# A change to a kernel

A Trainium2 kernel in Tile. Each change is traced through the code before it is run; then its result is given, and at the end why.

## The inputs

From the reference program:

~~~python
D_MODEL = 2048
BATCH = 1
SEQ = 512
DEPTH = 1
ROPE_THETA = 500000.0
EPS = 1e-6
A_GROUPS = 8
A_GROUP_DIM = 128
A_WIDTH = A_GROUPS * A_GROUP_DIM
CHUNK = 128
B_HEADS = 8
B_KV_HEADS = 2
B_HEAD_DIM = 128
B_WIDTH = B_HEADS * B_HEAD_DIM
IDX_HEADS = 16
IDX_DIM = 64
TOPK_MAX = 256
Q_BLOCK = 128
M_HEADS = 4
M_HEAD_DIM = 256
M_WIDTH = M_HEADS * M_HEAD_DIM
MEM_LEN = 256
SPLIT_SIZES = (
    A_WIDTH, A_WIDTH, A_WIDTH,
    B_WIDTH, B_KV_HEADS * B_HEAD_DIM, B_KV_HEADS * B_HEAD_DIM,
    B_WIDTH,
    IDX_HEADS * IDX_DIM, IDX_DIM, IDX_HEADS,
    M_WIDTH, M_WIDTH,
    D_MODEL, D_MODEL, D_MODEL,
)
D_IN = sum(SPLIT_SIZES)
SPLIT_OFFSETS = tuple(int(o) for o in np.cumsum(SPLIT_SIZES)[:-1])
kernel_name = 'hybrid_gmlp_dsa_memxattn_gated_block'
_first_inputs = setup_inputs
_narrow_inputs = setup_inputs
~~~

The reference program's inputs, by name, type and shape:

~~~text
x: float32 [1, 512, 2048]
mem: float32 [1, 256, 2048]
positions: int32 [1, 512]
norm_gain: float32 [1, 2048]
w_in: float32 [1, 2048, 14928]
gmlp_ln_gain: float32 [1, 1024]
gmlp_ln_bias: float32 [1, 1024]
spatial_w: float32 [1, 8, 128, 128]
spatial_b: float32 [1, 8, 128]
w_branch_a: float32 [1, 1024, 2048]
q_norm_gain: float32 [1, 128]
k_norm_gain: float32 [1, 128]
idx_k_ln_gain: float32 [1, 64]
idx_k_ln_bias: float32 [1, 64]
w_branch_b: float32 [1, 1024, 2048]
mem_norm_gain: float32 [1, 2048]
w_mem_kv: float32 [1, 2048, 2048]
mem_q_norm_gain: float32 [1, 256]
mem_k_norm_gain: float32 [1, 256]
w_branch_m: float32 [1, 1024, 2048]
w_out: float32 [1, 2048, 2048]
~~~

## The kernel

This version passes the check below.

~~~python
from collections import deque
from contextlib import ExitStack
import concourse.bass as bass
import concourse.tile as tile
from concourse import mybir
from concourse.masks import make_identity
from concourse._compat import with_exitstack
F32 = mybir.dt.float32
F32R = mybir.dt.float32r
BF16 = mybir.dt.bfloat16
I32 = mybir.dt.int32
AF = mybir.ActivationFunctionType
OP = mybir.AluOpType
AX = mybir.AxisListType
P = 128
D = 2048
T = 512
NT = T // P
KT = D // P
MEM = 256
EPS = 1e-6
TOPK = 128
FILL = -3.0e38
NEG = -1.0e30
O_AU, O_AV, O_AZ = 0, 1024, 2048
O_BQ, O_BK = 3072, 4096
O_BZ = 4608
O_IQ, O_IK = 5632, 6656
O_MQ, O_MZ = 6736, 7760
O_GA, O_GB, O_GM = 8784, 10832, 12880
D_IN = 14928
INV_FREQ = [
    1.0, 0.44036659598350525, 0.1939227432012558, 0.08539710193872452,
    0.03760603070259094, 0.016560440883040428, 0.007292664609849453, 0.0032114461064338684,
    0.0014142135623842478, 0.0006227724370546639, 0.00027424818836152554, 0.00012076973507646471,
    5.3182957344688475e-05, 2.34199997066753e-05, 1.0313385246263351e-05, 4.541670477919979e-06,
]
@with_exitstack
def hybrid_block(ctx: ExitStack, tc: tile.TileContext, a, out):
    nc = tc.nc
    V, S, G, PE, SP = nc.vector, nc.scalar, nc.gpsimd, nc.tensor, nc.sync
    pool = lambda name, bufs, **k: ctx.enter_context(tc.tile_pool(name=name, bufs=bufs, **k))
    const = pool("const", 1)
    hpool = pool("hpool", 1)
    ypool = pool("ypool", 1)
    wpool = pool("wpool", 3)
    big = pool("big", 7)
    mid = pool("mid", 4)
    tiny = pool("tiny", 4)
    ps_acc = pool("ps_acc", 4, space=bass.MemoryType.PSUM)
    ps_aux = pool("ps_aux", 4, space=bass.MemoryType.PSUM)
    dram = pool("dram", 1, space=bass.MemoryType.DRAM)
    def big8(shape, dt=F32):
        return big.tile(shape, dt, tag="b8", name="b8", padded_shape=[P, 2048] if len(shape) == 2 else None)
    def mid2(shape, dt=F32):
        return mid.tile(shape, dt, tag="s2", name="s2")
    def acc_bank():
        return ps_acc.tile([P, 512], F32, tag="acc", name="acc")
    def aux_bank():
        return ps_aux.tile([P, 512], F32, tag="aux", name="aux")
    tasks = deque()
    def submit(gen):
        tasks.append(gen)
        return gen
    credit = [0]
    def pump(budget):
        credit[0] += budget
        while credit[0] > 0 and tasks:
            try:
                credit[0] -= next(tasks[0])
            except StopIteration:
                tasks.popleft()
        if not tasks:
            credit[0] = 0
    def finish(gen):
        while gen in tasks:
            credit[0] = 0
            pump(1)
    ident = const.tile([P, P], F32, name="ident")
    make_identity(nc, ident)
    def row_bcast(name, src, n, eng=G):
        t = const.tile([P, n], F32, name=name)
        eng.dma_start(t, src.partition_broadcast(P) if src.ndim == 1 else src.to_broadcast([P, n]))
        return t
    CK = 2
    def split(hi, lo, src):
        S.copy(hi, src)
        V.tensor_tensor(lo, src, hi.bitcast(F32), op=OP.subtract)
    def chunks(w, c0, width, ktiles, with_load=None):
        wv = w.rearrange("(k p) c -> p k c", p=P)
        for k0 in range(0, ktiles, CK):
            raw = wpool.tile([P, CK, 512], F32, tag="raw", name="raw")
            if with_load:
                with_load(k0)
            for kk in range(CK) if with_load and k0 == 0 else (slice(0, CK),):
                k = k0 + kk if kk in range(CK) else slice(k0, k0 + CK)
                SP.dma_start(raw[:, kk, :width], wv[:, k, c0:c0 + width])
            for kk in range(CK):
                hi = wpool.tile([P, 512], F32R, tag="whi", name="whi", bufs=4)
                lo = wpool.tile([P, 512], F32R, tag="wlo", name="wlo", bufs=4)
                split(hi[:, :width], lo[:, :width], raw[:, kk, :width])
                yield k0 + kk, hi, lo
    def three(ps, lh, ll, rh, rl, first, last):
        PE.matmul(ps, lhsT=lh, rhs=rh, start=first, stop=False)
        PE.matmul(ps, lhsT=lh, rhs=rl, start=False, stop=False)
        PE.matmul(ps, lhsT=ll, rhs=rh, start=False, stop=last)
    def token_major(w, c0, act, ktiles, toks, width=512, budget=1900, make=None, with_load=None):
        ah, al = act
        ps = [acc_bank() for _ in toks]
        for k, hi, lo in chunks(w, c0, width, ktiles, with_load):
            if make:
                make(k)
            for i, t in enumerate(toks):
                ts = slice(t * P, (t + 1) * P)
                three(ps[i][:, :width], ah[:, k, ts], al[:, k, ts], hi[:, :width], lo[:, :width],
                      k == 0, k == ktiles - 1)
            pump(budget)
        return ps
    def feature_major(w, c0, act, ktiles, width=512, budget=1900):
        ah, al = act
        fs = [(f, min(P, width - f)) for f in range(0, width, P)]
        ps = [acc_bank() for _ in fs]
        for k, hi, lo in chunks(w, c0, width, ktiles):
            for i, (f, m) in enumerate(fs):
                PE.matmul(ps[i][:m], lhsT=hi[:, f:f + m], rhs=ah[:, k, :], start=(k == 0), stop=False)
                PE.matmul(ps[i][:m], lhsT=hi[:, f:f + m], rhs=al[:, k, :], start=False, stop=False)
                PE.matmul(ps[i][:m], lhsT=lo[:, f:f + m], rhs=ah[:, k, :], start=False, stop=(k == ktiles - 1))
            pump(budget)
        return ps
    def staggered(items, *stages):
        states = [list(it) for it in items]
        for i in range(len(states) + len(stages) - 1):
            for n in (0, *range(len(stages) - 1, 0, -1)):
                if 0 <= i - n < len(states):
                    yield stages[n](*states[i - n])
    def rstd(sums, n, scale, wide=False):
        if wide:
            t, r, u = mid2([P, n]), mid2([P, n]), mid2([P, n])
        else:
            t, r, u = (tiny.tile([P, n], F32, name=m, bufs=2) for m in ("rs_t", "rs_r", "rs_u"))
        V.tensor_scalar(t, sums, scale, EPS, op0=OP.mult, op1=OP.add)
        S.activation(u, t, AF.Sqrt)
        V.reciprocal(r, u)
        V.tensor_tensor(u, r, r, op=OP.mult)
        V.tensor_tensor(u, u, t, op=OP.mult)
        V.tensor_scalar(u, u, -0.5, 1.5, op0=OP.mult, op1=OP.add)
        V.tensor_tensor(r, r, u, op=OP.mult)
        return r
    mTh = ypool.tile([P, KT, MEM], F32R, tag="yh", name="mTh")
    mTl = ypool.tile([P, KT, MEM], F32R, tag="yl", name="mTl")
    hTh = hpool.tile([P, KT, T], F32R, tag="hh", name="hTh")
    hTl = hpool.tile([P, KT, T], F32R, tag="hl", name="hTl")
    hT = (hTh, hTl)
    w_in = a["w_in"]
    ones = const.tile([P, P], F32, name="ones")
    V.memset(ones, 1.0)
    mem_g = const.tile([P, KT], F32, name="mem_g")
    S.dma_start(mem_g, a["mem_norm_gain"])
    x_g = const.tile([P, KT], F32, name="x_g")
    S.dma_start(x_g, a["norm_gain"])
    score_all = const.tile([P, 9 * P], F32, name="score")
    mem_sq = score_all[:, :MEM]
    G.memset(mem_sq, 0.0)
    mem_raw = [big8([P, KT // 2, MEM]) for _ in range(2)]
    def mem_load(k):
        SP.dma_start(mem_raw[k // 8][:, k % 8:k % 8 + CK, :], a["mem"][:, k:k + CK, :])
    def mem_tile(k):
        m = mem_raw[k // 8][:, k % 8, :]
        S.activation(mTh[:, k, :], m, AF.Copy, scale=mem_g[:, k:k + 1])
        V.scalar_tensor_tensor(mTl[:, k, :], m, mem_g[:, k:k + 1], mTh[:, k, :].bitcast(F32),
                               op0=OP.mult, op1=OP.subtract)
        sq = mid2([P, MEM])
        G.tensor_tensor(sq, m, m, op=OP.mult)
        G.tensor_tensor(mem_sq, mem_sq, sq, op=OP.add)
    x_rb = []
    xs = []
    x_sum = []
    def x_squares():
        xs.extend(big8([P, 4, T]) for _ in range(4))
        acc = mid2([P, T])
        x_sum.append(acc)
        for k in range(KT):
            x = xs[k // 4][:, k % 4, :]
            if k % 2 == 0:
                SP.dma_start(xs[k // 4][:, k % 4:k % 4 + 2, :], a["xT"][:, k:k + 2, :])
            sq = mid2([P, T]) if k else acc
            V.tensor_tensor(sq, x, x, op=OP.mult)
            if k:
                V.tensor_tensor(acc, acc, sq, op=OP.add)
            yield 1200
    def x_scale():
        ss = aux_bank()
        PE.matmul(ss, lhsT=ones, rhs=x_sum[0], start=True, stop=True)
        x_rb.append(rstd(ss, T, 1.0 / D, wide=True))
    def x_tile(k):
        x = xs[k // 4][:, k % 4, :]
        V.scalar_tensor_tensor(x, x, x_g[:, k:k + 1], x_rb[0], op0=OP.mult, op1=OP.mult)
        split(hTh[:, k, :], hTl[:, k, :], x)
    inv = const.tile([P, 16], F32, name="inv")
    cc = const.tile([P, NT, 32], F32, name="cc")
    sn = const.tile([P, NT, 32], F32, name="sn")
    cc8 = const.tile([P, NT, 16], F32, name="cc8")
    sn8 = const.tile([P, NT, 16], F32, name="sn8")
    def rope_tables():
        import numpy as np
        for i, f in enumerate(INV_FREQ):
            G.memset(inv[:, i:i + 1], float(np.float32(f)))
        pos_i = const.tile([P, NT], I32, name="pos_i")
        SP.dma_start(pos_i, a["positions"].rearrange("b (t p) -> p (b t)", p=P), allow_slow_non_contiguous=True)
        pos = const.tile([P, NT], F32, name="pos")
        V.tensor_copy(pos, pos_i)
        ang = const.tile([P, NT, 16], F32, name="ang")
        kq = const.tile([P, NT, 16], F32, name="kq")
        V.tensor_tensor(ang, pos[:, :, None].to_broadcast([P, NT, 16]),
                        inv[:, None, :].to_broadcast([P, NT, 16]), op=OP.mult)
        for s in (20, 10, 0):
            whole = 2 * np.pi * 2.0 ** s
            c1 = np.floor(whole / 2.0 ** (s - 9)) * 2.0 ** (s - 9)
            c2 = np.floor((whole - c1) / 2.0 ** (s - 21)) * 2.0 ** (s - 21)
            c3 = whole - c1 - c2
            V.tensor_scalar(kq, ang, float(np.float32(1.0 / whole)), 12582912.0, op0=OP.mult, op1=OP.add)
            V.tensor_scalar(kq, kq, -12582912.0, None, op0=OP.add)
            for c in (c1, c2, c3):
                V.scalar_tensor_tensor(ang, kq, -float(c), ang, op0=OP.mult, op1=OP.add)
        V.tensor_scalar(ang, ang, 3.1415925, -3.1415925, op0=OP.min, op1=OP.max)
        S.activation(sn[:, :, 16:32], ang, AF.Sin)
        S.activation(kq, ang, AF.Sin, scale=0.5)
        yield 2500
        V.tensor_tensor(kq, kq, kq, op=OP.mult)
        V.tensor_scalar(cc[:, :, 0:16], kq, -2.0, 1.0, op0=OP.mult, op1=OP.add)
        V.tensor_copy(cc[:, :, 16:32], cc[:, :, 0:16])
        V.tensor_scalar(sn[:, :, 0:16], sn[:, :, 16:32], -1.0, None, op0=OP.mult)
        for d8, d in ((cc8, cc), (sn8, sn)):
            V.tensor_copy(d8.rearrange("p t (a i) -> p t a i", a=2),
                          d.rearrange("p t (a i two) -> p t a i two", a=2, two=2)[:, :, :, :, 0])
    def rope(q, c, s, half, toks):
        n, h = q.shape[1], q.shape[2]
        sh = [P, n, h, half]
        tmp = mid2([P, n, h, 2 * half])
        bc = lambda x, lo: x[:, toks, None, lo:lo + half].to_broadcast(sh)
        V.tensor_tensor(tmp[:, :, :, 0:half], q[:, :, :, half:2 * half], bc(s, 0), op=OP.mult)
        V.tensor_tensor(tmp[:, :, :, half:], q[:, :, :, 0:half], bc(s, half), op=OP.mult)
        for o in (0, half):
            V.tensor_tensor(q[:, :, :, o:o + half], q[:, :, :, o:o + half], bc(c, o), op=OP.mult)
        V.tensor_tensor(q[:, :, :, 0:2 * half], q[:, :, :, 0:2 * half], tmp, op=OP.add)
    def head_norm(q, gain):
        n, h, d = q.shape[1:]
        ss = tiny.tile([P, n * h], F32, name="hn_ss")
        for i in range(n):
            sq = mid2([P, h, d])
            S.activation(sq, q[:, i], AF.Square)
            V.tensor_reduce(ss[:, i * h:(i + 1) * h], sq, axis=AX.X, op=OP.add)
            yield 700
        r = rstd(ss, n * h, 1.0 / d)
        yield 800
        for i in range(n):
            V.tensor_tensor(q[:, i], q[:, i], r[:, i * h:(i + 1) * h, None].to_broadcast([P, h, d]), op=OP.mult)
            V.tensor_tensor(q[:, i], q[:, i], gain[:, None, :].to_broadcast([P, h, d]), op=OP.mult)
            yield 1200
    km = big8([P, 2, 1024])
    vm = big8([P, 2, 1024])
    mT = (mTh, mTl)
    w_kv = a["w_mem_kv"]
    mem_r = []
    def mem_scales():
        pt = aux_bank()
        for m in range(2):
            PE.matmul(pt[:, m:m + 1], lhsT=mem_sq[:, m * P:(m + 1) * P], rhs=ones[:, 0:1], start=True, stop=True)
        mem_r.append(rstd(pt[:, 0:2], 2, 1.0 / D))
        yield 500
    def mem_out(cg, ps):
        dst = km if cg < 2 else vm
        for m in range(2):
            S.activation(dst[:, m, (cg % 2) * 512:(cg % 2 + 1) * 512], ps[m], AF.Copy, scale=mem_r[0][:, m:m + 1])
        yield 100
    def late_scale(k):
        if k == 8:
            finish(x_sq)
            x_scale()
    for cg in range(4):
        ps = token_major(w_kv, cg * 512, mT, KT, (0, 1), budget=700, make={0: mem_tile, 3: late_scale}.get(cg),
                         with_load=None if cg else mem_load)
        if cg == 0:
            qg = row_bcast("qg", a["q_norm_gain"], P)
            kg = row_bcast("kg", a["k_norm_gain"], P)
            mqg = row_bcast("mqg", a["mem_q_norm_gain"], 256)
            mkg = row_bcast("mkg", a["mem_k_norm_gain"], 256)
            ikg = row_bcast("ikg", a["idx_k_ln_gain"], 64)
            ikb = row_bcast("ikb", a["idx_k_ln_bias"], 64)
            submit(mem_scales())
            submit(mem_out(cg, ps))
            x_sq = submit(x_squares())
        else:
            for _ in mem_out(cg, ps):
                pass
    kmT = big8([P, 8, MEM])
    def mem_keys():
        q = km.rearrange("p m (h d) -> p m h d", d=256)
        for m in range(2):
            yield from head_norm(q[:, m].rearrange("p (a h) d -> p a h d", a=2), mkg)
        for hd in range(0, 8, 2):
            pt = aux_bank().rearrange("p (a b) -> p a b", b=MEM)
            for j in range(2):
                for m in range(2):
                    PE.transpose(pt[:, j, m * P:(m + 1) * P], km[:, m, (hd + j) * P:(hd + j + 1) * P], ident)
            V.tensor_copy(kmT[:, hd:hd + 2, :], pt)
            yield 700
    ikh = const.tile([P, T], F32R, name="ikh")
    ikl = const.tile([P, T], F32R, name="ikl")
    iw = const.tile([P, NT, 16], F32, name="iw")
    bias_all = const.tile([P, 10 * P], BF16, name="bias")
    SC_AT = (None, 0, 2 * P, 5 * P)
    def packed(t, b, lead=0):
        o = 0 if b == 0 else SC_AT[b] + lead
        return t[:, o:o + (b + 1) * P]
    score = [None] + [packed(score_all, b) for b in range(1, NT)]
    bias = [packed(bias_all, b, P) for b in range(NT)]
    ik80 = mid2([80, T])
    def idx_keys():
        pt = aux_bank().rearrange("p (a b) -> p a b", b=P)
        for t in range(NT):
            PE.transpose(pt[:, t, :80], ik80[:, t * P:(t + 1) * P], ident[:80, :80])
        kx = mid2([P, NT, P])
        V.tensor_scalar(iw, pt[:, :, 64:80], 0.03125, None, op0=OP.mult)
        V.tensor_copy(kx[:, :, 0:64], pt[:, :, 0:64])
        yield 500
        x = kx[:, :, 0:64]
        st = tiny.tile([P, NT], F32, name="ik_s")
        sq = mid2([P, NT, 64])
        V.tensor_reduce(st, x, axis=AX.X, op=OP.add)
        V.tensor_scalar(st, st, 1.0 / 64, None, op0=OP.mult)
        V.tensor_tensor(x, x, st[:, :, None].to_broadcast([P, NT, 64]), op=OP.subtract)
        V.tensor_tensor(sq, x, x, op=OP.mult)
        V.tensor_reduce(st, sq, axis=AX.X, op=OP.add)
        yield 1300
        r = rstd(st, NT, 1.0 / 64)
        V.tensor_tensor(x, x, r[:, :, None].to_broadcast([P, NT, 64]), op=OP.mult)
        V.tensor_tensor(x, x, ikg[:, None, :].to_broadcast([P, NT, 64]), op=OP.mult)
        V.tensor_tensor(x, x, ikb[:, None, :].to_broadcast([P, NT, 64]), op=OP.add)
        rope(kx[:, :, None, 0:64], cc8, sn8, 8, slice(0, NT))
        V.tensor_copy(kx[:, :, 64:128], x)
        yield 2500
        pt = aux_bank()
        for t in range(NT):
            PE.transpose(pt[:, t * P:(t + 1) * P], kx[:, t, :], ident)
        split(ikh, ikl, pt)
        yield 600
    def idx_queries(g, q):
        rope(q.rearrange("p t (h d) -> p t h d", d=64), cc8, sn8, 8, slice(1, NT))
        yield 1500
        for half in range(2):
            qs = big8([P, 3, 4, 2, 64])
            src = q[:, :, half * 256:(half + 1) * 256].rearrange("p t (h d) -> p t h d", d=64)
            for t in range(3):
                S.copy(qs[:, t, :, 0, :].bitcast(F32R), src[:, t])
                V.tensor_tensor(qs[:, t, :, 1, :].bitcast(F32R), src[:, t], qs[:, t, :, 0, :], op=OP.subtract)
            yield 1200
            qT = big8([P, 4, 3 * P], F32R)
            for hh in range(4):
                pt = aux_bank()
                for t in range(3):
                    PE.transpose(pt[:, t * P:(t + 1) * P], qs[:, t, hh].rearrange("p a d -> p (a d)"), ident)
                V.tensor_copy(qT[:, hh, :], pt[:, :3 * P])
                yield 600
            for b in range(1, NT):
                n = (b + 1) * P
                sc = score[b]
                for hh in range(4):
                    h = g * 8 + half * 4 + hh
                    pl = aux_bank()
                    qb = qT[:, hh, (b - 1) * P:b * P]
                    PE.matmul(pl[:, :n], lhsT=qb, rhs=ikh[:, :n], start=True, stop=False)
                    PE.matmul(pl[:, :n], lhsT=qb, rhs=ikl[:, :n], start=False, stop=True)
                    rel = mid2([P, T])
                    S.activation(rel[:, :n], pl[:, :n], AF.Relu)
                    w = iw[:, b, h:h + 1]
                    if h == 0:
                        V.tensor_scalar(sc, rel[:, :n], w, None, op0=OP.mult)
                    else:
                        V.scalar_tensor_tensor(sc, rel[:, :n], w, sc, op0=OP.mult, op1=OP.add)
                    yield 600
    submit(rope_tables())
    for g in range(2):
        ps = token_major(w_in, O_IQ + g * 512, hT, KT, (1, 2, 3), make=None if g else x_tile, budget=1200 if g else 300)
        q = big8([P, 3, 512])
        for i in range(3):
            S.copy(q[:, i, :], ps[i])
        if g == 0:
            ik = feature_major(w_in, O_IK, hT, KT, width=80, budget=300)[0]
            S.copy(ik80, ik[:80])
            submit(idx_keys())
            mem_k = submit(mem_keys())
        submit(idx_queries(g, q))
    def causal(ap):
        G.affine_select(out=ap, in_=ap, pattern=[[-1, P]], compare_op=OP.is_ge, fill=NEG, base=0,
                        channel_multiplier=1)
    def top_k():
        G.memset(bias[0], 0.0)
        causal(bias[0])
        m8 = const.tile([P, 3, 8], F32, name="m8")
        for b in range(1, NT):
            d = score[b][:, b * P:(b + 1) * P]
            G.affine_select(out=d, in_=d, pattern=[[-1, P]], compare_op=OP.is_ge, fill=FILL, base=0,
                            channel_multiplier=1)
        yield 100
        for r in range(TOPK // 8):
            for b in range(1, NT):
                V.max(m8[:, b - 1, :], score[b])
                V.match_replace(score[b], m8[:, b - 1, :], score[b], FILL)
                yield 2.1 * P * (b + 1) + 150
        for b in range(1, NT):
            V.tensor_scalar(bias[b], score[b], FILL, NEG, op0=OP.not_equal, op1=OP.mult)
            causal(bias[b][:, b * P:(b + 1) * P])
            yield 500
    topk = submit(top_k())
    part = dram.tile([P, KT, T], F32, name="part")
    merged = {}
    def merge(w_branch, gcol, y, made, first, last):
        for cg in range(4):
            ps = feature_major(w_in, gcol + cg * 512, hT, KT)
            sg = big8([P, 4, T])
            for f in range(4):
                S.activation(sg[:, f, :], ps[f], AF.Sigmoid)
            finish(made)
            if not first:
                acc = big8([P, 4, T])
                G.dma_start(acc, part[:, cg * 4:cg * 4 + 4, :])
            ps = feature_major(w_branch, cg * 512, y, 8)
            for f in range(4):
                V.tensor_tensor(sg[:, f, :], sg[:, f, :], ps[f], op=OP.mult)
                if not first:
                    V.tensor_tensor(acc[:, f, :], acc[:, f, :], sg[:, f, :], op=OP.add)
            if last:
                merged[cg] = acc
            else:
                G.dma_start(part[:, cg * 4:cg * 4 + 4, :], sg if first else acc)
    def new_y():
        return (ypool.tile([P, 8, T], F32R, tag="yh", name="yh"), ypool.tile([P, 8, T], F32R, tag="yl", name="yl"))
    mem_qT = {}
    def mem_queries(g, q):
        yield from head_norm(q.rearrange("p t (h d) -> p t h d", d=256), mqg)
        qT = mem_qT[g] = big8([P, 4, T])
        for hd in range(4):
            pt = aux_bank()
            for t in range(NT):
                PE.transpose(pt[:, t * P:(t + 1) * P], q[:, t, hd * P:(hd + 1) * P], ident)
            S.copy(qT[:, hd, :], pt)
            yield 300
    def mem_attention(g, zs, y):
        qT = mem_qT[g]
        pT = big8([P, 4, T])
        sc = 256.0 ** -0.5
        prs = {}
        def weights(t):
            pl = aux_bank().rearrange("p (h m) -> p h m", m=MEM)
            for h in range(2):
                for dk in range(2):
                    PE.matmul(pl[:, h, :], lhsT=qT[:, 2 * h + dk, t * P:(t + 1) * P],
                              rhs=kmT[:, (2 * g + h) * 2 + dk, :], start=(dk == 0), stop=(dk == 1))
            st = tiny.tile([P, 3, 2], F32, name="ma_st")
            V.tensor_reduce(st[:, 0, :], pl, axis=AX.X, op=OP.max)
            V.tensor_scalar(st[:, 0, :], st[:, 0, :], -sc, None, op0=OP.mult)
            pr = prs[t] = mid2([P, 2, MEM])
            for h in range(2):
                S.activation(pr[:, h, :], pl[:, h, :], AF.Exp, bias=st[:, 0, h:h + 1], scale=sc,
                             accum_out=st[:, 1, h:h + 1])
            V.reciprocal(st[:, 2, :], st[:, 1, :])
            V.tensor_tensor(pr, pr, st[:, 2, :, None].to_broadcast([P, 2, MEM]), op=OP.mult)
            return 1400
        def turn(t):
            pr = prs.pop(t)
            pt = aux_bank().rearrange("p (a b) -> p a b", b=P)
            for j in range(4):
                PE.transpose(pt[:, j, :], pr[:, j // 2, (j % 2) * P:(j % 2 + 1) * P], ident)
            S.copy(pT[:, :, t * P:(t + 1) * P], pt)
            return 300
        yield from staggered([(t,) for t in range(NT)], weights, turn)
        for h in range(2):
            for dk in range(2):
                po = aux_bank()
                c = (2 * g + h) * 256 + dk * P
                for m in range(2):
                    PE.matmul(po, lhsT=vm[:, m, c:c + P], rhs=pT[:, 2 * h + m, :], start=(m == 0), stop=(m == 1))
                o = mid2([P, T])
                V.tensor_tensor(o, po, zs[:, 2 * h + dk, :], op=OP.mult)
                f = (2 * g + h) * 2 + dk
                split(y[0][:, f, :], y[1][:, f, :], o)
                yield 1300
    finish(mem_k)
    y = new_y()
    for g in range(2):
        ps = token_major(w_in, O_MQ + g * 512, hT, KT, range(NT))
        q = big8([P, NT, 512])
        for t in range(NT):
            S.copy(q[:, t, :], ps[t])
        submit(mem_queries(g, q))
        ps = feature_major(w_in, O_MZ + g * 512, hT, KT)
        zs = big8([P, 4, T])
        for f in range(4):
            S.activation(zs[:, f, :], ps[f], AF.Silu)
        last = submit(mem_attention(g, zs, y))
    merge(a["w_branch_m"], O_GM, y, last, True, False)
    ps = token_major(w_in, O_BK, hT, KT, range(NT))
    k_raw = big8([P, NT, 256])
    kTx = big8([P, 2, 2, T], F32R)
    vx = big8([P, 2, NT, 256], F32R)
    for t in range(NT):
        S.copy(k_raw[:, t, :], ps[t][:, 0:256])
        split(vx[:, 0, t, :], vx[:, 1, t, :], ps[t][:, 256:512])
    def turned(pair, src, c0):
        pt = aux_bank()
        for t in range(NT):
            PE.transpose(pt[:, t * P:(t + 1) * P], src[:, t, c0:c0 + P], ident)
        split(pair[0], pair[1], pt)
    def keys():
        k = k_raw.rearrange("p t (h d) -> p t h d", d=P)
        yield from head_norm(k, kg)
        rope(k, cc, sn, 16, slice(0, NT))
        yield 900
        for h in range(2):
            turned((kTx[:, 0, h, :], kTx[:, 1, h, :]), k_raw, h * P)
            yield 700
    submit(keys())
    def sparse_queries(q):
        qh = q.rearrange("p t (h d) -> p t h d", d=P)
        yield from head_norm(qh, qg)
        rope(qh, cc, sn, 16, slice(0, NT))
        yield 1800
    def sparse_attention(n, q, zs, y):
        for h0 in range(0, 4, 2):
            qT = big8([P, 2, 2, T], F32R)
            for h in range(2):
                turned((qT[:, 0, h, :], qT[:, 1, h, :]), q, (h0 + h) * P)
                yield 700
            pT = big8([P, 2, NT, 2, P], F32R)
            prs = {}
            def weights(b, h):
                w = (b + 1) * P
                wide = max(w, 256)
                pl = aux_bank()
                bs = slice(b * P, (b + 1) * P)
                three(pl[:, :wide], qT[:, 0, h, bs], qT[:, 1, h, bs], kTx[:, 0, n, :wide], kTx[:, 1, n, :wide],
                      True, True)
                pr = prs[b, h] = mid2([P, T])
                st = tiny.tile([P, 4], F32, name="sa_st")
                V.tensor_tensor_reduce(pr[:, :w], pl[:, :w], bias[b], scale=P ** -0.5, scalar=FILL,
                                       op0=OP.add, op1=OP.max, accum_out=st[:, 0:1])
                V.tensor_scalar(st[:, 1:2], st[:, 0:1], -1.0, None, op0=OP.mult)
                S.activation(pr[:, :w], pr[:, :w], AF.Exp, bias=st[:, 1:2], accum_out=st[:, 2:3])
                V.reciprocal(st[:, 3:4], st[:, 2:3])
                V.tensor_scalar(pr[:, :w], pr[:, :w], st[:, 3:4], None, op0=OP.mult)
                return 1.6 * w + 300
            def turn(b, h):
                pr = prs.pop((b, h))
                pt = aux_bank().rearrange("p (a c) -> p a c", c=P)
                for j in range(b + 1):
                    PE.transpose(pt[:, j, :], pr[:, j * P:(j + 1) * P], ident)
                split(pT[:, 0, :b + 1, h, :], pT[:, 1, :b + 1, h, :], pt[:, :b + 1, :])
                return 1.1 * (b + 1) * P + 70
            def values(b, h):
                if h == 0:
                    return 0
                po = aux_bank()[:, 0:256]
                vc = slice(n * P, (n + 1) * P)
                for j in range(b + 1):
                    three(po, vx[:, 0, j, vc], vx[:, 1, j, vc], pT[:, 0, j], pT[:, 1, j], j == 0, j == b)
                o = mid2([P, 2, P])
                f = slice(4 * n + h0, 4 * n + h0 + 2)
                bs = slice(b * P, (b + 1) * P)
                V.tensor_tensor(o, po.rearrange("p (h c) -> p h c", c=P), zs[:, h0:h0 + 2, bs], op=OP.mult)
                split(y[0][:, f, bs], y[1][:, f, bs], o)
                return 700
            yield from staggered([(b, h) for b in range(NT) for h in range(2)], weights, turn, values)
    finish(topk)
    y = new_y()
    for n in range(2):
        ps = token_major(w_in, O_BQ + n * 512, hT, KT, range(NT))
        q = big8([P, NT, 512])
        for t in range(NT):
            S.copy(q[:, t, :], ps[t])
        submit(sparse_queries(q))
        ps = feature_major(w_in, O_BZ + n * 512, hT, KT)
        zs = big8([P, 4, T])
        for f in range(4):
            S.activation(zs[:, f, :], ps[f], AF.Silu)
        last = submit(sparse_attention(n, q, zs, y))
    merge(a["w_branch_b"], O_GB, y, last, False, False)
    v = [None, None]
    for g in range(2):
        ps = token_major(w_in, O_AV + g * 512, hT, KT, range(NT))
        v[g] = big8([P, NT, 512])
        for t in range(NT):
            S.activation(v[g][:, t, :], ps[t], AF.Gelu_apprx_tanh)
    lnp = big8([P, 2, 1024])
    G.dma_start(lnp[:, 0, :], a["gmlp_ln_gain"].partition_broadcast(P))
    G.dma_start(lnp[:, 1, :], a["gmlp_ln_bias"].partition_broadcast(P))
    wsb = big8([P, 2, 1024])
    G.dma_start(wsb[:, 1, :], a["spatial_b"].rearrange("g t -> (g t)").partition_broadcast(P))
    wsT = wsb[:, 0, :].rearrange("p (g t) -> p g t", t=P)
    SP.dma_start(wsT, a["spatial_w"])
    G.affine_select(out=wsT, in_=wsT, pattern=[[0, 8], [1, P]], compare_op=OP.is_ge, fill=0.0, base=0,
                    channel_multiplier=-1)
    def gating_values():
        for t in range(NT):
            bs = tiny.tile([P, 2, 6], F32, name="bn_s")
            mv = tiny.tile([P, 2], F32, name="bn_a")
            for g in range(2):
                V.bn_stats(bs[:, g, :], v[g][:, t, :])
            V.bn_aggr(mv, bs)
            r = rstd(mv[:, 1:2], 1, 1.0)
            for g in range(2):
                x = v[g][:, t, :]
                c = slice(g * 512, (g + 1) * 512)
                V.tensor_scalar(x, x, mv[:, 0:1], r, op0=OP.subtract, op1=OP.mult)
                V.tensor_tensor(x, x, lnp[:, 0, c], op=OP.mult)
                V.tensor_tensor(x, x, lnp[:, 1, c], op=OP.add)
            yield 5000
    def gating(g2, u, y):
        for j in range(4):
            g = g2 * 4 + j
            pg = aux_bank()
            for c in range(NT):
                PE.matmul(pg[:, c * P:(c + 1) * P], lhsT=v[g2][:, c, j * P:(j + 1) * P], rhs=wsT[:, g, :],
                          start=True, stop=True)
            o = mid2([P, NT, P])
            V.tensor_tensor(o, pg.rearrange("p (c t) -> p c t", t=P),
                            wsb[:, 1, None, g * P:(g + 1) * P].to_broadcast([P, NT, P]), op=OP.add)
            o = o.rearrange("p c t -> p (c t)")
            V.tensor_tensor(o, o, u[:, j, :], op=OP.mult)
            split(y[0][:, g, :], y[1][:, g, :], o)
            yield 2500
    submit(gating_values())
    y = new_y()
    for g in range(2):
        ps = feature_major(w_in, O_AU + g * 512, hT, KT)
        u = big8([P, 4, T])
        for f in range(4):
            S.activation(u[:, f, :], ps[f], AF.Gelu_apprx_tanh)
        ps = feature_major(w_in, O_AZ + g * 512, hT, KT)
        for f in range(4):
            z = mid2([P, T])
            S.activation(z, ps[f], AF.Silu)
            V.tensor_tensor(u[:, f, :], u[:, f, :], z, op=OP.mult)
        last = submit(gating(g, u, y))
    merge(a["w_branch_a"], O_GA, y, last, False, True)
    gh = hpool.tile([P, KT, T], F32R, tag="hh", name="gh")
    gl = hpool.tile([P, KT, T], F32R, tag="hl", name="gl")
    for cg in range(4):
        for f in range(4):
            split(gh[:, cg * 4 + f, :], gl[:, cg * 4 + f, :], merged[cg][:, f, :])
    for cg in range(4):
        cs = slice(cg * 512, (cg + 1) * 512)
        ps = token_major(a["w_out"], cg * 512, (gh, gl), KT, range(NT))
        for t in range(NT):
            xr = mid2([P, 512])
            G.dma_start(xr, a["x"][t * P:(t + 1) * P, cs])
            V.tensor_tensor(xr, xr, ps[t], op=OP.add)
            (SP if cg == 3 else G).dma_start(out[t * P:(t + 1) * P, cs], xr)
_INS = ["x", "mem", "positions", "norm_gain", "w_in", "gmlp_ln_gain", "gmlp_ln_bias", "spatial_w", "spatial_b",
        "w_branch_a", "q_norm_gain", "k_norm_gain", "idx_k_ln_gain", "idx_k_ln_bias", "w_branch_b",
        "mem_norm_gain", "w_mem_kv", "mem_q_norm_gain", "mem_k_norm_gain", "w_branch_m", "w_out"]
def laid_out(inputs):
    import numpy as np
    arrays = {n: np.asarray(inputs[n]) if n == "positions" else np.asarray(inputs[n])[0] for n in _INS}
    tiles_first = lambda m: m.T.reshape(KT, P, -1).transpose(1, 0, 2)
    arrays["xT"] = tiles_first(arrays["x"])
    arrays["mem"] = tiles_first(arrays["mem"])
    for n in ("norm_gain", "mem_norm_gain"):
        arrays[n] = arrays[n].reshape(KT, P).T
    arrays["spatial_w"] = arrays["spatial_w"].transpose(2, 0, 1)
    return {n: np.ascontiguousarray(arr) for n, arr in arrays.items()}
def kernel(**inputs):
    import concourse.bacc as bacc
    from concourse.bass_utils import run_bass_kernel_spmd
    nc = bacc.Bacc("TRN2", target_bir_lowering=False, num_devices=1)
    arrays = laid_out(inputs)
    args = {n: nc.dram_tensor(n, arr.shape, mybir.dt.from_np(arr.dtype), kind="ExternalInput").ap()
            for n, arr in arrays.items()}
    out = nc.dram_tensor("out", (T, D), F32, kind="ExternalOutput").ap()
    with tile.TileContext(nc) as tc:
        hybrid_block(tc, args, out)
    r = run_bass_kernel_spmd(nc, [arrays], core_ids=[0])
    return r.results[0]["out"][None]
~~~

## The check

Each version is built for the chip and then run in the instruction-level simulator with its race detector on. The run must end, and the outputs must be finite and agree with the reference within bounds. A version can fail by a data race, a semaphore race, a deadlock, NaN or inf, wrong values, a read of memory that it has not written, or a refusal by the build. The simulator fills memory that was never written with NaN and refuses most reads of bytes that still belong to an earlier tile. Tile gives a tile its slot at its first write; tiles of one tag take their slots in the order in which the code first writes them, while other ready work may be reordered; a deadlock over slots is found when the kernel is built. The race detector takes semaphore waits and drains, with what follows from them, as order. Queue order serves between TensorE's matmuls and transposes, except in the row-tile case below; on another engine it does not order a compute instruction's write after an earlier compute instruction's read, whatever the distance. It also counts as data races, when nothing orders them, two engines on one PSUM bank and 32-partition quadrant, reads included; two matmuls from different row tiles of one tiling mode into one bank and quadrant; and two Pool instructions in which different Q7 cores both read or both write the same 16 partitions, the cores being counted from each operand's start partition. A wait on an engine's compute instruction covers its earlier compute instructions. Most reads of SBUF or PSUM bytes last written under another tensor's name are refused, padding included.

## Change 1, to the kernel above

~~~diff
--- before.py
+++ after.py
@@ -177,17 +177,15 @@
     x_sum = []
     def x_squares():
         xs.extend(big8([P, 4, T]) for _ in range(4))
-        acc = mid2([P, T])
-        x_sum.append(acc)
-        for k in range(KT):
+        x_sum.append(mid2([P, T]))
+    def x_pair(k0):
+        SP.dma_start(xs[k0 // 4][:, k0 % 4:k0 % 4 + 2, :], a["xT"][:, k0:k0 + 2, :])
+        for k in (k0, k0 + 1):
             x = xs[k // 4][:, k % 4, :]
-            if k % 2 == 0:
-                SP.dma_start(xs[k // 4][:, k % 4:k % 4 + 2, :], a["xT"][:, k:k + 2, :])
-            sq = mid2([P, T]) if k else acc
+            sq = mid2([P, T]) if k else x_sum[0]
             V.tensor_tensor(sq, x, x, op=OP.mult)
             if k:
-                V.tensor_tensor(acc, acc, sq, op=OP.add)
-            yield 1200
+                V.tensor_tensor(x_sum[0], x_sum[0], sq, op=OP.add)
     def x_scale():
         ss = aux_bank()
         PE.matmul(ss, lhsT=ones, rhs=x_sum[0], start=True, stop=True)
@@ -267,19 +265,30 @@
         for m in range(2):
             PE.matmul(pt[:, m:m + 1], lhsT=mem_sq[:, m * P:(m + 1) * P], rhs=ones[:, 0:1], start=True, stop=True)
         mem_r.append(rstd(pt[:, 0:2], 2, 1.0 / D))
-        yield 500
     def mem_out(cg, ps):
         dst = km if cg < 2 else vm
         for m in range(2):
             S.activation(dst[:, m, (cg % 2) * 512:(cg % 2 + 1) * 512], ps[m], AF.Copy, scale=mem_r[0][:, m:m + 1])
-        yield 100
+    def mem_evac(k):
+        if k == 4:
+            mem_scales()
+            mem_out(0, mem_ps[0])
+            x_squares()
+        if k >= 4 and k % 4 == 0:
+            x_pair((k - 4) // 2)
+    def x_pairs(k):
+        if k % 4 == 0:
+            x_pair(6 + k // 2)
     def late_scale(k):
+        if k == 0:
+            x_pair(14)
         if k == 8:
-            finish(x_sq)
             x_scale()
+    hooks = (mem_tile, mem_evac, x_pairs, late_scale)
+    mem_ps = []
     for cg in range(4):
-        ps = token_major(w_kv, cg * 512, mT, KT, (0, 1), budget=700, make={0: mem_tile, 3: late_scale}.get(cg),
-                         with_load=None if cg else mem_load)
+        mem_ps.append(token_major(w_kv, cg * 512, mT, KT, (0, 1), budget=700, make=hooks[cg],
+                                  with_load=None if cg else mem_load))
         if cg == 0:
             qg = row_bcast("qg", a["q_norm_gain"], P)
             kg = row_bcast("kg", a["k_norm_gain"], P)
@@ -287,12 +296,8 @@
             mkg = row_bcast("mkg", a["mem_k_norm_gain"], 256)
             ikg = row_bcast("ikg", a["idx_k_ln_gain"], 64)
             ikb = row_bcast("ikb", a["idx_k_ln_bias"], 64)
-            submit(mem_scales())
-            submit(mem_out(cg, ps))
-            x_sq = submit(x_squares())
         else:
-            for _ in mem_out(cg, ps):
-                pass
+            mem_out(cg, mem_ps[cg])
     kmT = big8([P, 8, MEM])
     def mem_keys():
         q = km.rearrange("p m (h d) -> p m h d", d=256)
~~~

### Trace

1. The hunks in order.
- `x_squares` loses its loop and its yields. It only extends `xs` with four `b8` tiles and appends one `s2` tile to `x_sum`.
- The new `x_pair(k0)` loads two k-tiles into `xs` by SP DMA and adds their squares into `x_sum[0]`, using up to two `s2` tiles.
- `mem_scales` and `mem_out` lose their yields. They touch one `aux` bank, `rs_*` tiles, `acc` banks, and `km`/`vm`.
- The new `mem_evac`, `x_pairs`, changed `late_scale`, `hooks` and `mem_ps` place this work inside `token_major` for cg 1 to 3.
- The three `submit` calls, `finish(x_sq)` and the loop that drained `mem_out` go away.

2. Do the functions still execute? A generator called plainly would do nothing. `mem_scales` ended in `yield 500`, `mem_out` in `yield 100`, and `x_squares` held `yield 1200`; all three lines are deleted. No other yield stands in those bodies, and `x_pair` has none. Plain calls such as `mem_scales()` therefore issue their instructions at once. `x_sq` was used only by `late_scale` and the deleted submit, so no dangling name remains.

3. Are the closures bound in time? `hooks` and `mem_ps = []` precede the loop. At cg 0, `mem_ps.append(token_major(...))` runs with `hooks[0] = mem_tile`, and entry 0 exists when cg 1 starts. At cg 1, k = 4, `mem_out(0, mem_ps[0])` finds it, and `mem_scales()` two lines earlier has filled `mem_r[0]`. After cg 1 the else branch reads `mem_ps[1]`, just appended. At cg 2 and 3 it reads entries 2 and 3. `if make:` is true for every hook.

4. Coverage of the sixteen x tiles.
- In cg 1, `k >= 4 and k % 4 == 0` gives k = 4, 8, 12, and `(k - 4) // 2` gives 0, 2, 4.
- In cg 2, k = 0, 4, 8, 12 gives `6 + k // 2` = 6, 8, 10, 12.
- In cg 3, k = 0 gives 14.

The pairs are 0, 2, ..., 14, each once. `x_squares()` runs in the same k = 4 call, before `x_pair(0)`, so `xs[0]` and `x_sum[0]` exist.

Pair 6 goes to `xs[1][:, 2:4, :]` from `a["xT"][:, 6:8, :]`, both [128, 2, 512]. Pair 14 goes to `xs[3][:, 2:4, :]`.

5. Is `x_sum[0]` read before it is written? For k = 0, `sq` is `x_sum[0]`, and `V.tensor_tensor(sq, x, x, op=OP.mult)` covers all 512 columns; `if k:` skips the add. For k = 1 a new `s2` tile is squared and added. The last pair adds k = 14 and 15 at cg 3, k = 0. `x_scale()` comes at cg 3, k = 8, later in the trace, so its matmul depends on all fifteen additions. The order of addition is unchanged, so the sums keep their values. This stands in for the removed `finish(x_sq)`.

6. Slots of `s2`, four in all. The sixteen `mem_tile` squares come first and each dies after its addition into `mem_sq`. `x_sum[0]` then holds one slot through cg 3, k = 8, leaving three for the rotating squares, each dead after its own addition. `rstd(..., wide=True)` wants three tiles, first written as t, u, r. With `x_sum[0]` done after the matmul, or even still held, 1 + 3 fits. No other code takes `s2` between, because `mem_scales` uses the narrow `tiny` form.

7. Slots of `b8`, seven in all, in the order of first writes: `mem_raw[0]`, `mem_raw[1]`, `km` (cg 1, k = 4), `xs[0]`, `xs[1]`, `xs[2]` (cg 2, k = 4), `xs[3]` (cg 2, k = 12). That makes seven. The eighth, `vm`, is first written by `mem_out(2, ...)` after cg 2. Would it wait on something later than itself? It needs a `mem_raw` slot, whose readers are the `mem_tile` operations of cg 0, all earlier and dependent on nothing in cg 2. `kmT` or a later tile takes the other. `km`, `vm` and four `xs` leave one slot until `x_tile` finishes. The tasks pumped during that stretch are only `rope_tables`, which takes no `b8` tile, so no cycle forms.

8. `acc` banks, four in all. cg 0 holds two and cg 1 two more. cg 2's first matmul needs cg 0's pair, released by the two ScalarE activations issued at cg 1, k = 4. cg 3 needs cg 1's pair, read by `mem_out(1)` after cg 1. Does that evacuation wait for a later matmul? It waits for `mem_r[0]`, hence the two small matmuls into an `aux` bank, whose inputs `mem_sq` and `ones` were complete from cg 0. cg 1's open accumulation does not feed them. This chain runs forward only.

9. PSUM interference: `mem_scales` now issues matmuls with `start=True` between cg 1's accumulating matmuls. A `first_mm` clears bits over its whole 2 KiB bank, as the Trainium skill's PSUM page states. Its target is an `aux` tile, [128, 512] fp32, one whole bank separate from the `acc` tiles, so cg 1's partial sums keep their bits. The two columns inside `pt` are each a single closed matmul: the second clears bits, not the data of column 0. The same separation covers `x_scale` inside cg 3.

10. Cross-engine order of the new accesses: SP writes `xs`, VectorE squares it, VectorE later overwrites it in `x_tile`. All go through tiles, and Tile generates the semaphores for RAW, WAR and WAW. The removed submit and finish calls were trace-time ordering, not semaphores. ScalarE's `mem_out` reads PSUM after PE stops writing that group, by the same tracking. The operands in `x_pair` are SBUF for VectorE, and DRAM source with SBUF destination for the DMA; those in `mem_out` are PSUM source with SBUF destination for ScalarE; all are legal.

11. The task queue afterward: with `tasks` empty during cg 0 to 3, `if not tasks: credit[0] = 0` keeps credit at zero. `rope_tables` is then the first task submitted, and the later queues start as they did once the x task had finished. `mem_sq`, which lies in `score_all`, is read in cg 1, well before `idx_queries` writes `score`.

12. Weighing: no fault was found. The riskiest new access is `mem_out(0, mem_ps[0])` inside cg 1, together with `vm` as eighth `b8` tile; `mem_scales()` on the line before it and the early death of `mem_raw` close both. The forecast is that the version builds, ends and matches the reference.

Verdict before the run: it passes the check (chance of passing: 94 in 100).

### Result

The version passed the check.

## Why change 1 passed

A near version read memory that it had not written, or went out of bounds:

~~~text
RuntimeError: Attempt to read data for sbuf tensor b8_459 (id: 105) accessed memory that's uninitialized
~~~

From that version to this one:

~~~diff
--- before.py
+++ after.py
@@ -281,4 +281,6 @@
             x_pair(6 + k // 2)
     def late_scale(k):
+        if k == 0:
+            x_pair(14)
         if k == 8:
             x_scale()
~~~

The place where it could most easily have broken is coverage: each of the eight x pairs now has its own hook trip. `x_pairs` reaches only pairs 6, 8, 10 and 12, and `mem_evac` only 0, 2 and 4. Pair 14 is loaded solely by the two lines `if k == 0:` and `x_pair(14)` in `late_scale`. Its DMA fills `xs[3][:, 2:4, :]`, before `x_scale()` at k = 8 and before `x_tile` scales the tiles.

The near version differs in exactly those lines. Without them `xs[3]` gets k-tiles 12 and 13 only, and `x_tile(14)` reads unwritten bytes in `V.scalar_tensor_tensor(x, x, x_g[:, k:k + 1], x_rb[0], ...)`. The message, an uninitialized read of `b8_459`, fits: the `xs` tiles carry the tag `b8`. The message does not name the instruction, so `x_tile(14)` is the likely reader. `x_sum[0]` would also have lacked two of sixteen squares (not run alone).

The rule is the checker's: most reads of memory never written are refused. Elsewhere the code holds: `b8` has seven slots, `vm` is the eighth tile and takes one freed by `mem_raw`, and `acc` banks of cg 0 are evacuated at cg 1, k = 4.

On a chip. No chip run of this version is shown, and a pass in the simulator leaves that open.

The trace in hindsight. Step 4 decided it: the trips give pairs 0, 2, 4, then 6, 8, 10, 12, then 14, "each once", and the near version fails for want of that last one. Step 5 adds that all sixteen squares precede `x_scale()`. Step 3 has one slip: "`mem_scales()` two lines earlier"; it stands one line before `mem_out(0, mem_ps[0])`, as step 12 says. The conclusion there is unaffected. The pass settles the slot doubts of steps 6 to 8 for the build and simulator.

To carry over. When a loop over tiles is cut into hook calls spread over several loops, list every index each hook issues and confirm that the union covers all tiles before the first consumer, the last pair included.
